# A change to a kernel

A Trainium2 kernel in Tile for eight cores. Each change is traced through the code before it is run; then its result is given, and at the end why.

## The inputs

From the reference program:

~~~python
D_MODEL = 2048
BATCH = 1
SEQ = 256
DEPTH = 1
HEAD_DIM = 128
A_HEADS = 4
A_WIDTH = A_HEADS * HEAD_DIM
A_BLOCK = 256
A_TOPK = 3
A_QCHUNK = 32
RPE_BUCKETS = 32
RPE_MAX_DIST = 128
B_HEADS = 4
B_DK = 128
B_DV = 256
B_KWIDTH = B_HEADS * B_DK
B_VWIDTH = B_HEADS * B_DV
B_LOWRANK = 16
B_GATE_NORM = 16.0
B_CHUNK = 64
C_GROUPS = 4
C_GROUP_DIM = 128
C_WIDTH = C_GROUPS * C_GROUP_DIM
C_CHUNK = 128
N_BRANCH = 3
D_FF = 4 * D_MODEL
EPS = 1e-6
NEG_INF = -1e30
IN_WIDTHS = (A_WIDTH, A_WIDTH, A_WIDTH, B_KWIDTH, B_KWIDTH, B_VWIDTH, B_VWIDTH, B_LOWRANK, C_WIDTH, C_WIDTH, D_MODEL, D_MODEL, D_MODEL)
IN_WIDTH = sum(IN_WIDTHS)
kernel_name = "hybrid_moba_gla_gmlp_block"
_first_inputs = setup_float32
_narrow_inputs = setup_float32
~~~

The reference program's inputs, by name, type and shape, before any split over the cores:

~~~text
x: bfloat16 [1, 256, 2048]
rpe_table: bfloat16 [32, 4]
norm1_g: bfloat16 [1, 2048]
w_in: bfloat16 [1, 2048, 11792]
q_norm_g: bfloat16 [1, 128]
k_norm_g: bfloat16 [1, 128]
gla_lr_w: bfloat16 [1, 16, 512]
gla_lr_b: bfloat16 [1, 512]
gla_out_g: bfloat16 [1, 256]
sg_ln_g: bfloat16 [1, 512]
sg_ln_b: bfloat16 [1, 512]
sg_w: bfloat16 [1, 4, 128, 128]
sg_b: bfloat16 [1, 4, 128]
w_br_a: bfloat16 [1, 512, 2048]
w_br_b: bfloat16 [1, 1024, 2048]
w_br_c: bfloat16 [1, 512, 2048]
w_o: bfloat16 [1, 2048, 2048]
norm2_g: bfloat16 [1, 2048]
w_ff1: bfloat16 [1, 2048, 8192]
w_ff2: bfloat16 [1, 8192, 2048]
~~~

## The kernel

This version passes the check below. Parts that the changes do not touch are left out, as marked.

~~~python
import contextlib
import math
import numpy as np
import concourse.bass as bass
from concourse import mybir
BF = mybir.dt.bfloat16
F32 = mybir.dt.float32
ACT = mybir.ActivationFunctionType
OP = mybir.AluOpType
AX = mybir.AxisListType
EPS = 1e-6
NEG = -1e30
GROUP = [list(range(8))]
C8 = ("core_a", "core_b", "hbm")
def input_shard_spec():
    return {
        "w_br_a": (None, None, C8),
        "w_br_b": (None, None, C8),
        "w_br_c": (None, None, C8),
        "w_o": (None, None, C8),
        "norm2_g": (None, C8),
        "w_ff1": (None, None, C8),
        "w_ff2": (None, None, C8),
    }
def _bias_basis():
    j = np.arange(512)
    dist = 255 - j
    n = np.maximum(dist, 0)
    nf = np.maximum(n, 1).astype(np.float32)
    large = 16 + (np.log(nf / np.float32(16)) / np.float32(math.log(8.0)) * np.float32(16)).astype(np.int32)
    large = np.minimum(large, 31)
    bucket = np.where(n < 16, n, large)
    basis = np.zeros((33, 512), np.float32)
    valid = dist >= 0
    basis[bucket[valid], j[valid]] = 1.0
    basis[32, ~valid] = NEG
    return basis
def kernel(tc, ins, outs):
# ... lines 39 to 41 left out
    spid = nc.sync.partition_id()
    w_in = ins["w_in"][0].rearrange("(k p) c -> p k c", p=128)
    c_ident = nc.inline_tensor(np.eye(128, dtype=np.float32), name="c_ident")
    c_basis = nc.inline_tensor(_bias_basis(), name="c_basis")
    s = np.arange(128)[:, None]
    t = np.arange(128)[None, :]
    gmask = ((s <= t) & (s // 64 == t // 64)).astype(np.float32)
    cmask = (s <= t).astype(np.float32)
    c_gmask = nc.inline_tensor(gmask, name="c_gmask")
    c_cmask = nc.inline_tensor(cmask, name="c_cmask")
    scr = nc.dram_tensor("bias_scr", [2, 128, 512], BF)
    with contextlib.ExitStack() as st:
        K = st.enter_context(tc.sbuf_pool(name="keep", bufs=1))
        PG = st.enter_context(tc.psum_pool(name="pg", bufs=2))
        PT = st.enter_context(tc.psum_pool(name="pt", bufs=2))
        PM = st.enter_context(tc.psum_pool(name="pm", bufs=4))
        def mmt(w=512):
            return PM.tile([128, 512], F32, name="mm")
        def gt_():
            return PG.tile([128, 512], F32, name="gg")
        def trt():
            return PT.tile([128, 8, 128], BF, name="tr")
        wbr = K.tile([128, 16, 256], BF, name="wbr")
        wo = K.tile([128, 16, 256], BF, name="wo")
        w1 = K.tile([128, 16, 1024], BF, name="w1")
        w2 = K.tile([128, 64, 256], BF, name="w2")
        gth = K.tile([128, 6, 256], BF, name="gth")
        ypay = K.tile([128, 512], BF, name="ypay")
        yall = K.tile([128, 8, 512], BF, name="yall")
        mpay = K.tile([128, 512], BF, name="mpay")
        mall = K.tile([128, 8, 512], BF, name="mall")
        hpay = K.tile([128, 512], BF, name="hpay")
        hall = K.tile([128, 8, 512], BF, name="hall")
        xo = K.tile([128, 2, 256], BF, name="xo")
        xoT = K.tile([128, 2, 256], F32, name="xoT")
        g2 = K.tile([128, 2], F32, name="g2")
        g2h = K.tile([128, 2], F32, name="g2h")
        hrow = K.tile([128, 2, 256], F32, name="hrow")
        ssq = K.tile([128, 2], F32, name="ssq")
        ident = K.tile([128, 128], BF, name="ident")
        identf = K.tile([128, 128], F32, name="identf")
        mhalf = K.tile([128, 2], F32, name="mhalf")
        nc.vector.memset(mhalf[:], -0.5)
        def rsq(ap):
            nc.gpsimd.tensor_tensor(out=ap, in0=ap, in1=mhalf[:, 0:ap.shape[1]], op=OP.pow)
        with tc.collective(replica_groups=GROUP, shared_outs=[yall[:], mall[:], hall[:]], sems=3) as cc:
            with tc.sbuf_pool(name="early", bufs=1) as E:
                pre = contextlib.ExitStack()
                X = pre.enter_context(tc.sbuf_pool(name="pre", bufs=1))
                x = X.tile([128, 2, 2048], BF, name="x")
                g1 = X.tile([128, 2048], BF, name="g1")
                xT = E.tile([128, 16, 256], BF, name="xT")
                wbuf = E.tile([128, 16, 1024], BF, name="wbuf")
                wg = E.tile([128, 3, 16, 256], BF, name="wg")
                rstd = E.tile([128, 2], F32, name="rstd")
                rbc = E.tile([128, 256], F32, name="rbc")
                xv = ins["x"][0].rearrange("(t p) d -> p t d", p=128)
                for i in range(2):
                    nc.sync.dma_start(out=x[:, i, :], in_=xv[:, i, :])
                nc.gpsimd.dma_start(out=identf[:], in_=c_ident[:, :])
                nc.scalar.dma_start(out=g1[:], in_=ins["norm1_g"][0:1, :].to_broadcast([128, 2048]))
                nc.vector.tensor_copy(ident[:], identf[:])
                ss = E.tile([128, 2], F32, name="ss")
                rb = E.tile([128, 2, 128], F32, name="rb")
                for i in range(2):
                    nc.scalar.activation(out=w2[:, 56:64, :].rearrange("p a b -> p (a b)"), in_=x[:, i, :], func=ACT.Square, accum_out=ss[:, i:i + 1])
                    xg = X.tile([128, 2048], BF, name=f"xg{i}")
                    nc.vector.tensor_tensor(out=xg[:], in0=x[:, i, :], in1=g1[:], op=OP.mult)
                    for b in range(2):
# ... lines 111 to 114 left out
                        if b == 0:
                            nc.vector.tensor_copy(xT[:, 0:8, i * 128:(i + 1) * 128], ps[:])
                        else:
                            nc.scalar.copy(xT[:, 8:16, i * 128:(i + 1) * 128], ps[:])
# ... lines 119 to 126 left out
                def gates():
                    for gi in range(3):
                        off = 5648 + 2048 * gi
                        nc.sync.dma_start(out=wg[:, gi], in_=w_in[:, :, bass.ds(spid * 256 + off, 256)])
                    for gi in range(3):
                        for j in range(2):
                            ps = gt_()
                            for k in range(16):
                                nc.tensor.matmul(ps[:, 0:256], lhsT=wg[:, gi, k, j * 128:(j + 1) * 128], rhs=xT[:, k, :], start=(k == 0), stop=(k == 15))
                            gl = E.tile([128, 256], F32, name="gl", bufs=2)
                            nc.vector.tensor_tensor(out=gl[:], in0=ps[:, 0:256], in1=rbc[:], op=OP.mult)
                            nc.scalar.activation(out=gth[:, gi * 2 + j, :], in_=gl[:], func=ACT.Tanh, scale=0.5)
                def load_wbr():
                    nc.sync.dma_start(out=wbr[:, 0:4], in_=ins["w_br_a"][0].rearrange("(k p) c -> p k c", p=128))
                    nc.sync.dma_start(out=wbr[:, 4:12], in_=ins["w_br_b"][0].rearrange("(k p) c -> p k c", p=128))
                    nc.sync.dma_start(out=wbr[:, 12:16], in_=ins["w_br_c"][0].rearrange("(k p) c -> p k c", p=128))
                def arm_b(A):
                    h = spid // 2
# ... lines 145 to 147 left out
                    nc.sync.dma_start(out=wlr, in_=w_in[:, :, 4608:4624])
                    nc.sync.dma_start(out=wk, in_=w_in[:, :, bass.ds(h * 128 + 2048, 128)])
                    nc.sync.dma_start(out=wq, in_=w_in[:, :, bass.ds(h * 128 + 1536, 128)])
                    nc.sync.dma_start(out=wv, in_=w_in[:, :, bass.ds(h * 256 + 2560, 256)])
                    nc.sync.dma_start(out=wr, in_=w_in[:, :, bass.ds(h * 256 + 3584, 256)])
                    lrw = A.tile([16, 128], BF, name="lrw")
                    nc.sync.dma_start(out=lrw[:], in_=ins["gla_lr_w"][0][:, bass.ds(h * 128, 128)])
                    lrb16 = A.tile([128, 1], BF, name="lrb16")
                    nc.sync.dma_start(out=lrb16[:], in_=ins["gla_lr_b"][0, bass.ds(h * 128, 128)].rearrange("(p o) -> p o", o=1))
                    ong = A.tile([128, 256], BF, name="ong")
                    nc.scalar.dma_start(out=ong[:], in_=ins["gla_out_g"][0:1, :].to_broadcast([128, 256]))
                    gm = A.tile([128, 128], F32, name="gm")
                    nc.scalar.dma_start(out=gm[:], in_=c_gmask[:, :])
                    gmi = A.tile([128, 128], mybir.dt.uint32, name="gmi")
                    nc.vector.tensor_copy(gmi[:], gm[:])
                    lrb = A.tile([128, 1], F32, name="lrb")
                    nc.vector.tensor_copy(lrb[:], lrb16[:])
                    rmask = A.tile([128, 4, 64], F32, name="rmask")
                    nc.gpsimd.memset(rmask[:], 1.0)
                    nc.gpsimd.memset(rmask[:, :, 0:1], 0.0)
                    qz = A.tile([128, 3, 128], BF, name="qz")
                    nc.gpsimd.memset(qz[:], 0.0)
                    a_sb = A.tile([128, 2, 128], BF, name="a_sb")
# ... lines 171 to 174 left out
                    lrT = A.tile([16, 256], BF, name="lrT")
# ... lines 176 to 181 left out
                    az = A.tile([128, 256], F32, name="az")
                    mz = A.tile([128, 256], F32, name="mz")
# ... lines 184 to 188 left out
                    bc = A.tile([128, 256], F32, name="bc")
                    nc.vector.tensor_tensor_scan(out=bc[:], data0=rmask[:].rearrange("p a b -> p (a b)"), data1=mz[:], initial=0.0, op0=OP.mult, op1=OP.add)
                    ep = A.tile([128, 256], F32, name="ep")
                    en = A.tile([128, 256], F32, name="en")
                    ed = A.tile([128, 256], F32, name="ed")
# ... lines 194 to 198 left out
                    epr = A.tile([128, 256], F32, name="epr")
# ... lines 200 to 202 left out
                    kinv = A.tile([128, 256], BF, name="kinv")
                    kend = A.tile([128, 256], BF, name="kend")
                    qd = A.tile([128, 256], BF, name="qd")
# ... lines 206 to 217 left out
                    kes = A.tile([128, 2, 128], BF, name="kes")
# ... lines 219 to 224 left out
                    v = A.tile([128, 2, 256], BF, name="v")
# ... lines 226 to 230 left out
                    S = []
                    for c in range(3):
# ... lines 233 to 235 left out
                        sc = A.tile([128, 256], BF, name=f"S{c}")
# ... lines 237 to 243 left out
                    rs = A.tile([128, 2, 256], F32, name="rs")
                    rl = A.tile([128, 2, 256], F32, name="rl")
                    hr = A.tile([128, 2], F32, name="hr")
# ... lines 247 to 254 left out
                    oss = A.tile([128, 2], F32, name="oss")
                    yb = A.tile([128, 2, 256], BF, name="yb")
                    for i in range(2):
# ... lines 258 to 264 left out
                        oj = A.tile([128, 256], F32, name="oj")
# ... lines 266 to 273 left out
                def arm_a(A):
                    a = spid // 4
                    wq, wk, wv = wbuf[:, :, 0:256], wbuf[:, :, 256:512], wbuf[:, :, 512:768]
                    nc.sync.dma_start(out=wq, in_=w_in[:, :, bass.ds(a * 256, 256)])
                    nc.sync.dma_start(out=wk, in_=w_in[:, :, bass.ds(a * 256 + 512, 256)])
                    nc.sync.dma_start(out=wv, in_=w_in[:, :, bass.ds(a * 256 + 1024, 256)])
                    tab = A.tile([33, 2], BF, name="tab")
                    nc.vector.memset(tab[:], 1.0)
                    nc.sync.dma_start(out=tab[0:32, :], in_=ins["rpe_table"][:, bass.ds(a * 2, 2)])
                    basis = A.tile([33, 512], BF, name="basis")
                    nc.gpsimd.dma_start(out=basis[:], in_=c_basis[:, :])
                    tabb = A.tile([33, 2, 128], BF, name="tabb")
                    nc.vector.tensor_copy(tabb[:], tab[:].rearrange("p (h o) -> p h o", o=1).to_broadcast([33, 2, 128]))
                    rrs = A.tile([128, 2, 512], BF, name="rrs")
# ... lines 288 to 292 left out
                    bias = A.tile([128, 2, 2, 256], BF, name="bias")
# ... lines 294 to 296 left out
                    qg16 = A.tile([128, 2], BF, name="qg16")
                    nc.scalar.dma_start(out=qg16[:, 0:1], in_=ins["q_norm_g"][0, :].rearrange("(p o) -> p o", o=1))
                    nc.scalar.dma_start(out=qg16[:, 1:2], in_=ins["k_norm_g"][0, :].rearrange("(p o) -> p o", o=1))
                    qkg = A.tile([128, 1], F32, name="qkg")
                    qgf = A.tile([128, 2], F32, name="qgf")
                    nc.vector.tensor_copy(qgf[:], qg16[:])
                    nc.vector.tensor_scalar(out=qkg[:], in0=qgf[:, 0:1], scalar1=qgf[:, 1:2], scalar2=128 ** -0.5, op0=OP.mult, op1=OP.mult)
                    r2 = A.tile([128, 2], F32, name="r2")
                    nc.vector.tensor_tensor(out=r2[:], in0=rstd[:], in1=rstd[:], op=OP.mult)
                    nc.vector.tensor_scalar(out=r2[:], in0=r2[:], scalar1=1.0 / 128, scalar2=None, op0=OP.mult)
                    qkT = A.tile([128, 2, 2, 256], BF, name="qkT")
                    qs = A.tile([128, 2, 4], F32, name="qs")
                    for qi, w in ((0, wq), (1, wk)):
                        pq = mmt()
                        for i in range(2):
                            for k in range(16):
                                nc.tensor.matmul(pq[:, i * 256:(i + 1) * 256], lhsT=xT[:, k, i * 128:(i + 1) * 128], rhs=w[:, k, :], start=(k == 0), stop=(k == 15))
                            for hh in range(2):
                                qj = A.tile([128, 128], F32, name="qj")
# ... lines 316 to 320 left out
                            qn = A.tile([128, 2, 128], BF, name="qn", bufs=2)
# ... lines 322 to 330 left out
                    v = A.tile([128, 2, 256], BF, name="va")
# ... lines 332 to 336 left out
                    pT = A.tile([128, 2, 3, 128], BF, name="pT")
                    for hh in range(2):
                        for i in range(2):
# ... lines 340 to 342 left out
                            sc = A.tile([128, 256], F32, name="sc", bufs=2)
                            mx = A.tile([128, 2], F32, name="mx", bufs=2)
                            nc.vector.tensor_tensor(out=sc[:, 0:n], in0=pc[:, 0:n], in1=bias[:, i, hh, 0:n], op=OP.add)
                            nc.vector.tensor_reduce(out=mx[:, 0:1], in_=sc[:, 0:n], axis=AX.X, op=OP.max, negate=True)
                            p = A.tile([128, 256], BF, name="p", bufs=2)
# ... lines 348 to 360 left out
                def arm_c(A):
                    half = pid // 4
                    wv, wu = wbuf[:, :, 0:512], wbuf[:, :, 512:1024]
                    for b in range(2):
                        nc.sync.dma_start(out=wv[:, 8 * b:8 * b + 8], in_=w_in[:, 8 * b:8 * b + 8, 5136:5648])
                    for b in range(2):
                        nc.sync.dma_start(out=wu[:, 8 * b:8 * b + 8], in_=w_in[:, 8 * b:8 * b + 8, 4624:5136])
                    xc = A.tile([128, 16, 128], BF, name="xc")
                    nc.vector.tensor_copy(xc[:], xT[:, :, bass.ds(half * 128, 128)])
                    rc = A.tile([128, 1], F32, name="rc")
                    nc.vector.tensor_copy(rc[:], rstd[:, bass.ds(half, 1)])
                    rbcc = A.tile([128, 128], F32, name="rbcc")
                    nc.vector.tensor_copy(rbcc[:], rbc[:, bass.ds(half * 128, 128)])
                    lng = A.tile([128, 512], BF, name="lng")
                    lnb = A.tile([128, 512], BF, name="lnb")
                    sgb = A.tile([128, 512], BF, name="sgb")
                    sgw = A.tile([128, 4, 128], BF, name="sgw")
                    nc.scalar.dma_start(out=lng[:], in_=ins["sg_ln_g"][0:1, :].to_broadcast([128, 512]))
                    nc.scalar.dma_start(out=lnb[:], in_=ins["sg_ln_b"][0:1, :].to_broadcast([128, 512]))
                    nc.scalar.dma_start(out=sgb[:], in_=ins["sg_b"].rearrange("o g t -> o (g t)").to_broadcast([128, 512]))
                    nc.scalar.dma_start(out=sgw[:], in_=ins["sg_w"][0].rearrange("g t s -> t g s"))
                    cm = A.tile([128, 128], F32, name="cm")
                    nc.gpsimd.dma_start(out=cm[:], in_=c_cmask[:, :])
                    cmi = A.tile([128, 128], mybir.dt.uint16, name="cmi")
                    nc.vector.tensor_copy(cmi[:], cm[:])
                    wT = A.tile([128, 4, 128], BF, name="wT")
                    nc.vector.memset(wT[:], 0.0)
                    pt = trt()
                    for g in range(4):
                        nc.tensor.transpose(pt[:, g, :], sgw[:, g, :], ident[:])
                    for g in range(4):
                        nc.vector.copy_predicated(out=wT[:, g, :], mask=cmi[:], data=pt[:, g, :])
                    pv = mmt()
                    for k in range(16):
                        nc.tensor.matmul(pv[:], lhsT=xc[:, k, :], rhs=wv[:, k, :], start=(k == 0), stop=(k == 15))
                    gv = A.tile([128, 512], F32, name="gv")
                    mu = A.tile([128, 4], F32, name="mu")
                    nc.scalar.activation(out=gv[:], in_=pv[:], func=ACT.Gelu_apprx_tanh, scale=rc[:], accum_out=mu[:, 0:1])
                    nc.vector.tensor_scalar(out=mu[:, 1:2], in0=mu[:, 0:1], scalar1=-1.0 / 512, scalar2=None, op0=OP.mult)
                    gj = A.tile([128, 512], F32, name="gj")
                    nc.scalar.activation(out=gj[:], in_=gv[:], func=ACT.Square, bias=mu[:, 1:2], accum_out=mu[:, 2:3])
                    nc.vector.tensor_scalar(out=mu[:, 2:3], in0=mu[:, 2:3], scalar1=1.0 / 512, scalar2=EPS, op0=OP.mult, op1=OP.add)
                    rsq(mu[:, 2:3])
                    nc.vector.tensor_scalar(out=gv[:], in0=gv[:], scalar1=mu[:, 1:2], scalar2=mu[:, 2:3], op0=OP.add, op1=OP.mult)
                    nc.vector.tensor_tensor(out=gv[:], in0=gv[:], in1=lng[:], op=OP.mult)
                    vl = A.tile([128, 512], BF, name="vl")
                    nc.vector.tensor_tensor(out=vl[:], in0=gv[:], in1=lnb[:], op=OP.add)
                    pu = mmt()
                    for g in range(4):
                        for k in range(16):
                            nc.tensor.matmul(pu[:, g * 128:(g + 1) * 128], lhsT=wu[:, k, g * 128:(g + 1) * 128], rhs=xc[:, k, :], start=(k == 0), stop=(k == 15))
                    ul = A.tile([128, 4, 128], F32, name="ul")
                    nc.vector.tensor_tensor(out=ul[:], in0=pu[:].rearrange("p (g t) -> p g t", g=4), in1=rbcc[:].rearrange("p (o t) -> p o t", o=1).to_broadcast([128, 4, 128]), op=OP.mult)
                    nc.scalar.activation(out=ul[:], in_=ul[:], func=ACT.Gelu_apprx_tanh)
                    pm = mmt()
                    for g in range(4):
                        nc.tensor.matmul(pm[:, g * 128:(g + 1) * 128], lhsT=vl[:, g * 128:(g + 1) * 128], rhs=wT[:, g, :], start=True, stop=True)
                    mx = A.tile([128, 512], F32, name="mxc")
                    nc.vector.tensor_tensor(out=mx[:], in0=pm[:], in1=sgb[:], op=OP.add)
                    nc.vector.tensor_tensor(out=ypay[:], in0=mx[:], in1=ul[:].rearrange("p g t -> p (g t)"), op=OP.mult)
                with tc.If(pid % 2 == 1) as odd:
                    with tc.If(pid % 4 == 1) as isa:
                        with tc.sbuf_pool(name="arma", bufs=1) as A:
# ... lines 424 to 426 left out
                    with isa.Else():
                        with tc.sbuf_pool(name="armc", bufs=1) as A:
# ... lines 429 to 431 left out
                with odd.Else():
                    with tc.sbuf_pool(name="armb", bufs=1) as A:
# ... lines 434 to 438 left out
            nc.sync.dma_start(out=wo[:], in_=ins["w_o"][0].rearrange("(k p) c -> p k c", p=128))
            nc.sync.dma_start(out=xo[:], in_=ins["x"][0].rearrange("(t p) d -> p t d", p=128)[:, :, bass.ds(spid * 256, 256)])
            g2b = K.tile([128, 2], BF, name="g2b")
            nc.sync.dma_start(out=g2b[:], in_=ins["norm2_g"][0, :].rearrange("(j p) -> p j", p=128))
            nc.vector.tensor_copy(g2[:], g2b[:])
# ... lines 444 to 450 left out
            w1v = ins["w_ff1"][0].rearrange("(k p) c -> p k c", p=128)
            for b in range(8):
                nc.sync.dma_start(out=w1[:, 2 * b:2 * b + 2], in_=w1v[:, 2 * b:2 * b + 2])
            w2v = ins["w_ff2"][0].rearrange("(r p) c -> p r c", p=128)
            for b in range(8):
                nc.sync.dma_start(out=w2[:, 8 * b:8 * b + 8], in_=w2v[:, 8 * b:8 * b + 8])
            def ya(i):
                return yall[:, 1 + 4 * (i // 2), (i % 2) * 256:(i % 2) * 256 + 256]
            def yb_(i):
                return yall[:, 2 * (i // 2), (i % 2) * 256:(i % 2) * 256 + 256]
            def yc(g):
                return yall[:, 3:8:4, g * 128:(g + 1) * 128]
            with tc.sbuf_pool(name="mid", bufs=1) as M:
                for j in range(2):
                    cols = slice(j * 128, (j + 1) * 128)
                    acc = None
                    for gi, src, base, n in ((0, ya, 0, 4), (2, yc, 12, 4), (1, yb_, 4, 8)):
# ... lines 468 to 473 left out
                        m = M.tile([128, 256], F32, name=f"m{gi}", bufs=2)
# ... lines 475 to 477 left out
                        else:
                            dst = mpay[:, j * 256:(j + 1) * 256] if gi == 1 else m[:]
                            nc.vector.tensor_tensor(out=dst, in0=acc[:], in1=m[:], op=OP.add)
                            acc = m
                inc = cc.remote_dma_broadcast_einops(mall[:], mpay[:], remote_sem=cc.sems[1], repeat="R p f -> S p R f")
                cc.wait_inc(cc.sems[1], inc, acquire=[mall[:]])
                for j in range(2):
                    ps = mmt()
                    for k in range(16):
                        nc.tensor.matmul(ps[:, 0:256], lhsT=wo[:, k, j * 128:(j + 1) * 128], rhs=mall[:, k // 2, (k % 2) * 256:(k % 2) * 256 + 256], start=(k == 0), stop=(k == 15))
                    nc.vector.scalar_tensor_tensor(out=hpay[:, j * 256:(j + 1) * 256], in0=ps[:, 0:256], scalar=g2h[:, j:j + 1], in1=xoT[:, j, :], op0=OP.mult, op1=OP.add)
                inc = cc.remote_dma_broadcast_einops(hall[:], hpay[:], remote_sem=cc.sems[2], repeat="R p f -> S p R f")
                cc.wait_inc(cc.sems[2], inc, acquire=[hall[:]])
                for i in range(2):
                    ps = mmt()
                    for k in range(16):
                        c0 = (k % 2) * 256 + i * 128
                        nc.tensor.matmul(ps[:, 0:256], lhsT=mall[:, k // 2, c0:c0 + 128], rhs=wo[:, k, :], start=(k == 0), stop=(k == 15))
                    nc.vector.scalar_tensor_tensor(out=hrow[:, i, :], in0=ps[:, 0:256], scalar=0.5, in1=xo[:, i, :], op0=OP.mult, op1=OP.add)
                    hj = M.tile([128, 256], F32, name="hj")
                    nc.scalar.activation(out=hj[:], in_=hrow[:, i, :], func=ACT.Square, accum_out=ssq[:, i:i + 1])
        with tc.sbuf_pool(name="late", bufs=1) as L:
            NP = 4
            apay = [L.tile([128, 516 if q == 0 else 512], BF, name=f"ap{q}") for q in range(NP)]
            aall = [L.tile([128, 8, 516 if q == 0 else 512], BF, name=f"aa{q}") for q in range(NP)]
            fpay = L.tile([128, 2, 256], BF, name="fpay")
            fall = [L.tile([128, 8, 256], BF, name=f"fall{i}") for i in range(2)]
            tot = L.tile([128, 2], F32, name="tot")
            with tc.collective(replica_groups=GROUP, shared_outs=[a[:] for a in aall] + [f[:] for f in fall], sems=NP + 2) as cc:
                nc.vector.tensor_copy(apay[0][:, 512:514], ssq[:])
                nc.vector.tensor_tensor(out=apay[0][:, 514:516], in0=ssq[:], in1=apay[0][:, 512:514], op=OP.subtract)
                for q in range(NP):
                    for mm in range(2):
                        m = q * 2 + mm
                        ps = mmt()
                        for k in range(16):
                            nc.tensor.matmul(ps[:, 0:256], lhsT=w1[:, k, m * 128:(m + 1) * 128], rhs=hall[:, k // 2, (k % 2) * 256:(k % 2) * 256 + 256], start=(k == 0), stop=(k == 15))
                        rl = L.tile([128, 256], F32, name="rl", bufs=2)
                        nc.scalar.activation(out=rl[:], in_=ps[:, 0:256], func=ACT.Relu)
                        nc.vector.tensor_tensor(out=apay[q][:, mm * 256:(mm + 1) * 256], in0=rl[:], in1=rl[:], op=OP.mult)
                    inc = cc.remote_dma_broadcast_einops(aall[q][:], apay[q][:], remote_sem=cc.sems[q], repeat="R p f -> S p R f")
                    cc.wait_inc(cc.sems[q], inc, acquire=[aall[q][:]])
                tot4 = L.tile([128, 4], F32, name="tot4")
# ... lines 521 to 525 left out
                for q in range(NP):
                    seq = [(r, mm, i) for r in range(8) for mm in range(2) for i in range(2)]
                    if q == NP - 1:
                        seq.sort(key=lambda z: z[2])
                    for r, mm, i in seq:
# ... lines 531 to 540 left out
~~~

## The check

Each version is built for the chip and then run in the instruction-level simulator with its race detector on. The run must end, and the outputs must be finite and agree with the reference within bounds. A version can fail by a data race, a semaphore race, a deadlock, NaN or inf, wrong values, a read of memory that it has not written, or a refusal by the build. The simulator fills memory that was never written with NaN and refuses most reads of bytes that still belong to an earlier tile. Tile gives a tile its slot at its first write; tiles of one tag take their slots in the order in which the code first writes them, while other ready work may be reordered; a deadlock over slots is found when the kernel is built.

## Change 1, to the kernel above

~~~diff
--- before.py
+++ after.py
@@ -41,16 +41,21 @@
     pid = nc.partition_id()
     spid = nc.sync.partition_id()
     w_in = ins["w_in"][0].rearrange("(k p) c -> p k c", p=128)
-    c_ident = nc.inline_tensor(np.eye(128, dtype=np.float32), name="c_ident")
     c_basis = nc.inline_tensor(_bias_basis(), name="c_basis")
-    s = np.arange(128)[:, None]
-    t = np.arange(128)[None, :]
-    gmask = ((s <= t) & (s // 64 == t // 64)).astype(np.float32)
-    cmask = (s <= t).astype(np.float32)
-    c_gmask = nc.inline_tensor(gmask, name="c_gmask")
-    c_cmask = nc.inline_tensor(cmask, name="c_cmask")
     scr = nc.dram_tensor("bias_scr", [2, 128, 512], BF)
+    DEP = mybir.DependencyInfo(mybir.DependencyClass.Sync, mybir.DependencyReason.DATA)
+    chain = []
+    holds = []
+    def load(dst, src):
+        d = nc.sync.dma_start(out=dst, in_=src)
+        for w in holds:
+            tc.add_manual_dep(d.ins, w, DEP, reason="load behind exchange")
+        holds.clear()
+        if len(chain) >= 4:
+            tc.add_manual_dep(d.ins, chain[-4], DEP, reason="bounded loads in flight")
+        chain.append(d.ins.name)
     with contextlib.ExitStack() as st:
+        st.enter_context(tc.manual_schedule(engines={mybir.EngineType.SP}))
         K = st.enter_context(tc.sbuf_pool(name="keep", bufs=1))
         PG = st.enter_context(tc.psum_pool(name="pg", bufs=2))
         PT = st.enter_context(tc.psum_pool(name="pt", bufs=2))
@@ -69,9 +74,9 @@
         ypay = K.tile([128, 512], BF, name="ypay")
         yall = K.tile([128, 8, 512], BF, name="yall")
         mpay = K.tile([128, 512], BF, name="mpay")
-        mall = K.tile([128, 8, 512], BF, name="mall")
+        mall = [K.tile([128, 8, 256], BF, name=f"mall{j}") for j in range(2)]
         hpay = K.tile([128, 512], BF, name="hpay")
-        hall = K.tile([128, 8, 512], BF, name="hall")
+        hall = [K.tile([128, 8, 256], BF, name=f"hall{j}") for j in range(2)]
         xo = K.tile([128, 2, 256], BF, name="xo")
         xoT = K.tile([128, 2, 256], F32, name="xoT")
         g2 = K.tile([128, 2], F32, name="g2")
@@ -84,7 +89,16 @@
         nc.vector.memset(mhalf[:], -0.5)
         def rsq(ap):
             nc.gpsimd.tensor_tensor(out=ap, in0=ap, in1=mhalf[:, 0:ap.shape[1]], op=OP.pow)
-        with tc.collective(replica_groups=GROUP, shared_outs=[yall[:], mall[:], hall[:]], sems=3) as cc:
+        ones = K.tile([128, 128], F32, name="ones")
+        nc.gpsimd.memset(ones[:], 1.0)
+        nc.gpsimd.affine_select(out=identf[:], in_=ones[:], pattern=[[-1, 128]], compare_op=OP.is_equal, fill=0.0, base=0, channel_multiplier=1)
+        nc.vector.tensor_copy(ident[:], identf[:])
+        warm = K.tile([128, 512], BF, name="warm")
+        nc.vector.memset(warm[:], 0.0)
+        wps = PG.tile([128, 512], F32, name="gg")
+        for _ in range(9):
+            nc.tensor.matmul(wps[:], lhsT=warm[:, 0:128], rhs=warm[:], start=True, stop=True)
+        with tc.collective(replica_groups=GROUP, shared_outs=[yall[:]] + [m[:] for m in mall] + [m[:] for m in hall], sems=5) as cc:
             with tc.sbuf_pool(name="early", bufs=1) as E:
                 pre = contextlib.ExitStack()
                 X = pre.enter_context(tc.sbuf_pool(name="pre", bufs=1))
@@ -96,26 +110,27 @@
                 rstd = E.tile([128, 2], F32, name="rstd")
                 rbc = E.tile([128, 256], F32, name="rbc")
                 xv = ins["x"][0].rearrange("(t p) d -> p t d", p=128)
+                nc.scalar.dma_start(out=g1[:], in_=ins["norm1_g"][0:1, :].to_broadcast([128, 2048]))
                 for i in range(2):
-                    nc.sync.dma_start(out=x[:, i, :], in_=xv[:, i, :])
-                nc.gpsimd.dma_start(out=identf[:], in_=c_ident[:, :])
-                nc.scalar.dma_start(out=g1[:], in_=ins["norm1_g"][0:1, :].to_broadcast([128, 2048]))
-                nc.vector.tensor_copy(ident[:], identf[:])
+                    load(x[:, i, :], xv[:, i, :])
                 ss = E.tile([128, 2], F32, name="ss")
                 rb = E.tile([128, 2, 128], F32, name="rb")
                 for i in range(2):
                     nc.scalar.activation(out=w2[:, 56:64, :].rearrange("p a b -> p (a b)"), in_=x[:, i, :], func=ACT.Square, accum_out=ss[:, i:i + 1])
                     xg = X.tile([128, 2048], BF, name=f"xg{i}")
-                    nc.vector.tensor_tensor(out=xg[:], in0=x[:, i, :], in1=g1[:], op=OP.mult)
+                    for b in range(2):
+                        hs = slice(b * 1024, (b + 1) * 1024)
+                        nc.vector.tensor_tensor(out=xg[:, hs], in0=x[:, i, hs], in1=g1[:, hs], op=OP.mult)
                     for b in range(2):
                         ps = trt()
                         for k in range(8):
                             kk = b * 8 + k
                             nc.tensor.transpose(ps[:, k, :], xg[:, kk * 128:(kk + 1) * 128], ident[:])
-                        if b == 0:
-                            nc.vector.tensor_copy(xT[:, 0:8, i * 128:(i + 1) * 128], ps[:])
+                        dst = xT[:, 8 * b:8 * b + 8, i * 128:(i + 1) * 128]
+                        if i == 1 and b == 1:
+                            nc.scalar.copy(dst, ps[:])
                         else:
-                            nc.scalar.copy(xT[:, 8:16, i * 128:(i + 1) * 128], ps[:])
+                            nc.vector.tensor_copy(dst, ps[:])
                     nc.vector.tensor_scalar(out=rstd[:, i:i + 1], in0=ss[:, i:i + 1], scalar1=1.0 / 2048, scalar2=EPS, op0=OP.mult, op1=OP.add)
                     rsq(rstd[:, i:i + 1])
                     nc.vector.tensor_copy(rb[:, i, :], rstd[:, i:i + 1].to_broadcast([128, 128]))
@@ -127,7 +142,8 @@
                 def gates():
                     for gi in range(3):
                         off = 5648 + 2048 * gi
-                        nc.sync.dma_start(out=wg[:, gi], in_=w_in[:, :, bass.ds(spid * 256 + off, 256)])
+                        for b in range(4):
+                            load(wg[:, gi, 4 * b:4 * b + 4], w_in[:, 4 * b:4 * b + 4, bass.ds(spid * 256 + off, 256)])
                     for gi in range(3):
                         for j in range(2):
                             ps = gt_()
@@ -137,29 +153,30 @@
                             nc.vector.tensor_tensor(out=gl[:], in0=ps[:, 0:256], in1=rbc[:], op=OP.mult)
                             nc.scalar.activation(out=gth[:, gi * 2 + j, :], in_=gl[:], func=ACT.Tanh, scale=0.5)
                 def load_wbr():
-                    nc.sync.dma_start(out=wbr[:, 0:4], in_=ins["w_br_a"][0].rearrange("(k p) c -> p k c", p=128))
-                    nc.sync.dma_start(out=wbr[:, 4:12], in_=ins["w_br_b"][0].rearrange("(k p) c -> p k c", p=128))
-                    nc.sync.dma_start(out=wbr[:, 12:16], in_=ins["w_br_c"][0].rearrange("(k p) c -> p k c", p=128))
+                    for n, base, cnt in (("w_br_a", 0, 4), ("w_br_c", 12, 4), ("w_br_b", 4, 8)):
+                        for b in range(cnt // 4):
+                            load(wbr[:, base + 4 * b:base + 4 * b + 4], ins[n][0].rearrange("(k p) c -> p k c", p=128)[:, 4 * b:4 * b + 4])
                 def arm_b(A):
+                    chain.clear()
                     h = spid // 2
                     wlr = wbuf[:, :, 0:16]
                     wk, wq = wbuf[:, :, 16:144], wbuf[:, :, 144:272]
                     wv, wr = wbuf[:, :, 272:528], wbuf[:, :, 528:784]
-                    nc.sync.dma_start(out=wlr, in_=w_in[:, :, 4608:4624])
-                    nc.sync.dma_start(out=wk, in_=w_in[:, :, bass.ds(h * 128 + 2048, 128)])
-                    nc.sync.dma_start(out=wq, in_=w_in[:, :, bass.ds(h * 128 + 1536, 128)])
-                    nc.sync.dma_start(out=wv, in_=w_in[:, :, bass.ds(h * 256 + 2560, 256)])
-                    nc.sync.dma_start(out=wr, in_=w_in[:, :, bass.ds(h * 256 + 3584, 256)])
+                    load(wlr, w_in[:, :, 4608:4624])
                     lrw = A.tile([16, 128], BF, name="lrw")
                     nc.sync.dma_start(out=lrw[:], in_=ins["gla_lr_w"][0][:, bass.ds(h * 128, 128)])
                     lrb16 = A.tile([128, 1], BF, name="lrb16")
                     nc.sync.dma_start(out=lrb16[:], in_=ins["gla_lr_b"][0, bass.ds(h * 128, 128)].rearrange("(p o) -> p o", o=1))
+                    for w, off, n in ((wk, 2048, 128), (wq, 1536, 128), (wv, 2560, 256), (wr, 3584, 256)):
+                        for b in range(4):
+                            load(w[:, 4 * b:4 * b + 4, :], w_in[:, 4 * b:4 * b + 4, bass.ds(h * n + off, n)])
                     ong = A.tile([128, 256], BF, name="ong")
-                    nc.scalar.dma_start(out=ong[:], in_=ins["gla_out_g"][0:1, :].to_broadcast([128, 256]))
-                    gm = A.tile([128, 128], F32, name="gm")
-                    nc.scalar.dma_start(out=gm[:], in_=c_gmask[:, :])
+                    nc.gpsimd.dma_start(out=ong[:], in_=ins["gla_out_g"][0:1, :].to_broadcast([128, 256]))
+                    gm = A.tile([128, 2, 64], F32, name="gm")
+                    nc.gpsimd.affine_select(out=gm[:].rearrange("p a b -> p (a b)"), in_=ones[:], pattern=[[1, 128]], compare_op=OP.is_ge, fill=0.0, base=0, channel_multiplier=-1)
+                    nc.gpsimd.affine_select(out=gm[:, 1, :], in_=gm[:, 1, :], pattern=[[0, 64]], compare_op=OP.is_ge, fill=0.0, base=-64, channel_multiplier=1)
                     gmi = A.tile([128, 128], mybir.dt.uint32, name="gmi")
-                    nc.vector.tensor_copy(gmi[:], gm[:])
+                    nc.vector.tensor_copy(gmi[:], gm[:].rearrange("p a b -> p (a b)"))
                     lrb = A.tile([128, 1], F32, name="lrb")
                     nc.vector.tensor_copy(lrb[:], lrb16[:])
                     rmask = A.tile([128, 4, 64], F32, name="rmask")
@@ -272,11 +289,12 @@
                             nc.tensor.transpose(pt[:, j, :], yb[:, i, j * 128:(j + 1) * 128], ident[:])
                         nc.vector.tensor_copy(ypay[:].rearrange("p (j t) -> p j t", j=2)[:, :, i * 128:(i + 1) * 128], pt[:, 0:2, :])
                 def arm_a(A):
+                    chain.clear()
                     a = spid // 4
                     wq, wk, wv = wbuf[:, :, 0:256], wbuf[:, :, 256:512], wbuf[:, :, 512:768]
-                    nc.sync.dma_start(out=wq, in_=w_in[:, :, bass.ds(a * 256, 256)])
-                    nc.sync.dma_start(out=wk, in_=w_in[:, :, bass.ds(a * 256 + 512, 256)])
-                    nc.sync.dma_start(out=wv, in_=w_in[:, :, bass.ds(a * 256 + 1024, 256)])
+                    for w, off in ((wq, 0), (wk, 512), (wv, 1024)):
+                        for b in range(4):
+                            load(w[:, 4 * b:4 * b + 4, :], w_in[:, 4 * b:4 * b + 4, bass.ds(a * 256 + off, 256)])
                     tab = A.tile([33, 2], BF, name="tab")
                     nc.vector.memset(tab[:], 1.0)
                     nc.sync.dma_start(out=tab[0:32, :], in_=ins["rpe_table"][:, bass.ds(a * 2, 2)])
@@ -295,8 +313,8 @@
                         n = 128 * (i + 1)
                         nc.gpsimd.dma_start(out=bias[:, i, :, 0:n], in_=bass.AP(tensor=scr, offset=255 - 128 * i, ap=[[511, 128], [128 * 512, 2], [1, n]]))
                     qg16 = A.tile([128, 2], BF, name="qg16")
-                    nc.scalar.dma_start(out=qg16[:, 0:1], in_=ins["q_norm_g"][0, :].rearrange("(p o) -> p o", o=1))
-                    nc.scalar.dma_start(out=qg16[:, 1:2], in_=ins["k_norm_g"][0, :].rearrange("(p o) -> p o", o=1))
+                    nc.gpsimd.dma_start(out=qg16[:, 0:1], in_=ins["q_norm_g"][0, :].rearrange("(p o) -> p o", o=1))
+                    nc.gpsimd.dma_start(out=qg16[:, 1:2], in_=ins["k_norm_g"][0, :].rearrange("(p o) -> p o", o=1))
                     qkg = A.tile([128, 1], F32, name="qkg")
                     qgf = A.tile([128, 2], F32, name="qgf")
                     nc.vector.tensor_copy(qgf[:], qg16[:])
@@ -359,12 +377,12 @@
                         nc.tensor.matmul(py[:, 128:256], lhsT=v[:, 1, vs], rhs=pT[:, hh, 2, :], start=False, stop=True)
                         nc.scalar.copy(ypay[:, hh * 256:(hh + 1) * 256], py[:, 0:256])
                 def arm_c(A):
+                    chain.clear()
                     half = pid // 4
                     wv, wu = wbuf[:, :, 0:512], wbuf[:, :, 512:1024]
-                    for b in range(2):
-                        nc.sync.dma_start(out=wv[:, 8 * b:8 * b + 8], in_=w_in[:, 8 * b:8 * b + 8, 5136:5648])
-                    for b in range(2):
-                        nc.sync.dma_start(out=wu[:, 8 * b:8 * b + 8], in_=w_in[:, 8 * b:8 * b + 8, 4624:5136])
+                    for w, off in ((wv, 5136), (wu, 4624)):
+                        for b in range(8):
+                            load(w[:, 2 * b:2 * b + 2], w_in[:, 2 * b:2 * b + 2, off:off + 512])
                     xc = A.tile([128, 16, 128], BF, name="xc")
                     nc.vector.tensor_copy(xc[:], xT[:, :, bass.ds(half * 128, 128)])
                     rc = A.tile([128, 1], F32, name="rc")
@@ -375,12 +393,12 @@
                     lnb = A.tile([128, 512], BF, name="lnb")
                     sgb = A.tile([128, 512], BF, name="sgb")
                     sgw = A.tile([128, 4, 128], BF, name="sgw")
-                    nc.scalar.dma_start(out=lng[:], in_=ins["sg_ln_g"][0:1, :].to_broadcast([128, 512]))
-                    nc.scalar.dma_start(out=lnb[:], in_=ins["sg_ln_b"][0:1, :].to_broadcast([128, 512]))
-                    nc.scalar.dma_start(out=sgb[:], in_=ins["sg_b"].rearrange("o g t -> o (g t)").to_broadcast([128, 512]))
-                    nc.scalar.dma_start(out=sgw[:], in_=ins["sg_w"][0].rearrange("g t s -> t g s"))
+                    nc.gpsimd.dma_start(out=lng[:], in_=ins["sg_ln_g"][0:1, :].to_broadcast([128, 512]))
+                    nc.gpsimd.dma_start(out=lnb[:], in_=ins["sg_ln_b"][0:1, :].to_broadcast([128, 512]))
+                    nc.gpsimd.dma_start(out=sgb[:], in_=ins["sg_b"].rearrange("o g t -> o (g t)").to_broadcast([128, 512]))
+                    nc.gpsimd.dma_start(out=sgw[:], in_=ins["sg_w"][0].rearrange("g t s -> t g s"))
                     cm = A.tile([128, 128], F32, name="cm")
-                    nc.gpsimd.dma_start(out=cm[:], in_=c_cmask[:, :])
+                    nc.gpsimd.affine_select(out=cm[:], in_=ones[:], pattern=[[1, 128]], compare_op=OP.is_ge, fill=0.0, base=0, channel_multiplier=-1)
                     cmi = A.tile([128, 128], mybir.dt.uint16, name="cmi")
                     nc.vector.tensor_copy(cmi[:], cm[:])
                     wT = A.tile([128, 4, 128], BF, name="wT")
@@ -420,26 +438,38 @@
                     nc.vector.tensor_tensor(out=ypay[:], in0=mx[:], in1=ul[:].rearrange("p g t -> p (g t)"), op=OP.mult)
                 with tc.If(pid % 2 == 1) as odd:
                     with tc.If(pid % 4 == 1) as isa:
-                        with tc.sbuf_pool(name="arma", bufs=1) as A:
+                        with tc.sbuf_pool(name="arma", bufs=1, reuse_waits="tile") as A:
                             arm_a(A)
                             gates()
                             load_wbr()
                     with isa.Else():
-                        with tc.sbuf_pool(name="armc", bufs=1) as A:
+                        with tc.sbuf_pool(name="armc", bufs=1, reuse_waits="tile") as A:
                             arm_c(A)
                             gates()
                             load_wbr()
                 with odd.Else():
-                    with tc.sbuf_pool(name="armb", bufs=1) as A:
+                    with tc.sbuf_pool(name="armb", bufs=1, reuse_waits="tile") as A:
                         arm_b(A)
                         gates()
                         load_wbr()
             inc = cc.remote_dma_broadcast_einops(yall[:], ypay[:], remote_sem=cc.sems[0], repeat="R p f -> S p R f")
             cc.wait_inc(cc.sems[0], inc, acquire=[yall[:]])
-            nc.sync.dma_start(out=wo[:], in_=ins["w_o"][0].rearrange("(k p) c -> p k c", p=128))
+            chain.clear()
+            g2b = K.tile([128, 2], BF, name="g2b")
             nc.sync.dma_start(out=xo[:], in_=ins["x"][0].rearrange("(t p) d -> p t d", p=128)[:, :, bass.ds(spid * 256, 256)])
-            g2b = K.tile([128, 2], BF, name="g2b")
             nc.sync.dma_start(out=g2b[:], in_=ins["norm2_g"][0, :].rearrange("(j p) -> p j", p=128))
+            w1v = ins["w_ff1"][0].rearrange("(k p) c -> p k c", p=128)
+            w2v = ins["w_ff2"][0].rearrange("(r q m p) c -> p r q m c", p=128, q=4, m=2)
+            w2s = w2[:].rearrange("p (r q m) c -> p r q m c", q=4, m=2)
+            def load_w1(q):
+                for b in range(4):
+                    load(w1[:, 4 * b:4 * b + 4, q * 256:(q + 1) * 256], w1v[:, 4 * b:4 * b + 4, q * 256:(q + 1) * 256])
+            def load_w2(q):
+                for b in range(4):
+                    rr = slice(4 * (b // 2), 4 * (b // 2) + 4)
+                    load(w2s[:, rr, q, b % 2], w2v[:, rr, q, b % 2])
+            for b in range(4):
+                load(wo[:, 4 * b:4 * b + 4], ins["w_o"][0].rearrange("(k p) c -> p k c", p=128)[:, 4 * b:4 * b + 4])
             nc.vector.tensor_copy(g2[:], g2b[:])
             nc.vector.tensor_scalar(out=g2h[:], in0=g2[:], scalar1=0.5, scalar2=None, op0=OP.mult)
             pt = trt()
@@ -448,18 +478,13 @@
                     nc.tensor.transpose(pt[:, j * 2 + i, :], xo[:, i, j * 128:(j + 1) * 128], ident[:])
             for j in range(2):
                 nc.vector.tensor_scalar(out=xoT[:, j, :], in0=pt[:, j * 2:j * 2 + 2, :].rearrange("p a b -> p (a b)"), scalar1=g2[:, j:j + 1], scalar2=None, op0=OP.mult)
-            w1v = ins["w_ff1"][0].rearrange("(k p) c -> p k c", p=128)
-            for b in range(8):
-                nc.sync.dma_start(out=w1[:, 2 * b:2 * b + 2], in_=w1v[:, 2 * b:2 * b + 2])
-            w2v = ins["w_ff2"][0].rearrange("(r p) c -> p r c", p=128)
-            for b in range(8):
-                nc.sync.dma_start(out=w2[:, 8 * b:8 * b + 8], in_=w2v[:, 8 * b:8 * b + 8])
             def ya(i):
                 return yall[:, 1 + 4 * (i // 2), (i % 2) * 256:(i % 2) * 256 + 256]
             def yb_(i):
                 return yall[:, 2 * (i // 2), (i % 2) * 256:(i % 2) * 256 + 256]
             def yc(g):
                 return yall[:, 3:8:4, g * 128:(g + 1) * 128]
+            mlast = []
             with tc.sbuf_pool(name="mid", bufs=1) as M:
                 for j in range(2):
                     cols = slice(j * 128, (j + 1) * 128)
@@ -477,22 +502,31 @@
                             acc = m
                         else:
                             dst = mpay[:, j * 256:(j + 1) * 256] if gi == 1 else m[:]
-                            nc.vector.tensor_tensor(out=dst, in0=acc[:], in1=m[:], op=OP.add)
+                            last = nc.vector.tensor_tensor(out=dst, in0=acc[:], in1=m[:], op=OP.add)
                             acc = m
-                inc = cc.remote_dma_broadcast_einops(mall[:], mpay[:], remote_sem=cc.sems[1], repeat="R p f -> S p R f")
-                cc.wait_inc(cc.sems[1], inc, acquire=[mall[:]])
+                    mlast.append(last)
+                load_w1(0)
                 for j in range(2):
-                    ps = mmt()
-                    for k in range(16):
-                        nc.tensor.matmul(ps[:, 0:256], lhsT=wo[:, k, j * 128:(j + 1) * 128], rhs=mall[:, k // 2, (k % 2) * 256:(k % 2) * 256 + 256], start=(k == 0), stop=(k == 15))
-                    nc.vector.scalar_tensor_tensor(out=hpay[:, j * 256:(j + 1) * 256], in0=ps[:, 0:256], scalar=g2h[:, j:j + 1], in1=xoT[:, j, :], op0=OP.mult, op1=OP.add)
-                inc = cc.remote_dma_broadcast_einops(hall[:], hpay[:], remote_sem=cc.sems[2], repeat="R p f -> S p R f")
-                cc.wait_inc(cc.sems[2], inc, acquire=[hall[:]])
+                    inc = cc.remote_dma_broadcast_einops(mall[j][:], mpay[:, j * 256:(j + 1) * 256], remote_sem=cc.sems[1 + j], repeat="R p f -> S p R f")
+                    cc.wait_inc(cc.sems[1 + j], inc, acquire=[mall[j][:]])
+                holds.append(mlast[1].ins.name)
+                load_w1(1)
+                pso = [mmt() for _ in range(2)]
+                for jj in range(2):
+                    for j in range(2):
+                        for r in range(8):
+                            nc.tensor.matmul(pso[j][:, 0:256], lhsT=wo[:, 2 * r + jj, j * 128:(j + 1) * 128], rhs=mall[jj][:, r, :], start=(jj == 0 and r == 0), stop=(jj == 1 and r == 7))
+                for j in range(2):
+                    hl = nc.vector.scalar_tensor_tensor(out=hpay[:, j * 256:(j + 1) * 256], in0=pso[j][:, 0:256], scalar=g2h[:, j:j + 1], in1=xoT[:, j, :], op0=OP.mult, op1=OP.add)
+                    inc = cc.remote_dma_broadcast_einops(hall[j][:], hpay[:, j * 256:(j + 1) * 256], remote_sem=cc.sems[3 + j], repeat="R p f -> S p R f")
+                    cc.wait_inc(cc.sems[3 + j], inc, acquire=[hall[j][:]])
+                holds.append(hl.ins.name)
+                load_w1(2)
+                load_w1(3)
                 for i in range(2):
                     ps = mmt()
                     for k in range(16):
-                        c0 = (k % 2) * 256 + i * 128
-                        nc.tensor.matmul(ps[:, 0:256], lhsT=mall[:, k // 2, c0:c0 + 128], rhs=wo[:, k, :], start=(k == 0), stop=(k == 15))
+                        nc.tensor.matmul(ps[:, 0:256], lhsT=mall[k % 2][:, k // 2, i * 128:(i + 1) * 128], rhs=wo[:, k, :], start=(k == 0), stop=(k == 15))
                     nc.vector.scalar_tensor_tensor(out=hrow[:, i, :], in0=ps[:, 0:256], scalar=0.5, in1=xo[:, i, :], op0=OP.mult, op1=OP.add)
                     hj = M.tile([128, 256], F32, name="hj")
                     nc.scalar.activation(out=hj[:], in_=hrow[:, i, :], func=ACT.Square, accum_out=ssq[:, i:i + 1])
@@ -506,28 +540,33 @@
             with tc.collective(replica_groups=GROUP, shared_outs=[a[:] for a in aall] + [f[:] for f in fall], sems=NP + 2) as cc:
                 nc.vector.tensor_copy(apay[0][:, 512:514], ssq[:])
                 nc.vector.tensor_tensor(out=apay[0][:, 514:516], in0=ssq[:], in1=apay[0][:, 512:514], op=OP.subtract)
+                pcur = None
                 for q in range(NP):
+                    pss = [mmt() for _ in range(2)]
+                    seq = [(mm, jj, r) for mm in range(2) for jj in range(2) for r in range(8)]
+                    if q == 0:
+                        seq.sort(key=lambda z: (z[1], z[0]))
+                    for mm, jj, r in seq:
+                        m = q * 2 + mm
+                        nc.tensor.matmul(pss[mm][:, 0:256], lhsT=w1[:, 2 * r + jj, m * 128:(m + 1) * 128], rhs=hall[jj][:, r, :], start=(jj == 0 and r == 0), stop=(jj == 1 and r == 7))
                     for mm in range(2):
-                        m = q * 2 + mm
-                        ps = mmt()
-                        for k in range(16):
-                            nc.tensor.matmul(ps[:, 0:256], lhsT=w1[:, k, m * 128:(m + 1) * 128], rhs=hall[:, k // 2, (k % 2) * 256:(k % 2) * 256 + 256], start=(k == 0), stop=(k == 15))
                         rl = L.tile([128, 256], F32, name="rl", bufs=2)
-                        nc.scalar.activation(out=rl[:], in_=ps[:, 0:256], func=ACT.Relu)
-                        nc.vector.tensor_tensor(out=apay[q][:, mm * 256:(mm + 1) * 256], in0=rl[:], in1=rl[:], op=OP.mult)
+                        nc.scalar.activation(out=rl[:], in_=pss[mm][:, 0:256], func=ACT.Relu)
+                        al = nc.vector.tensor_tensor(out=apay[q][:, mm * 256:(mm + 1) * 256], in0=rl[:], in1=rl[:], op=OP.mult)
                     inc = cc.remote_dma_broadcast_einops(aall[q][:], apay[q][:], remote_sem=cc.sems[q], repeat="R p f -> S p R f")
                     cc.wait_inc(cc.sems[q], inc, acquire=[aall[q][:]])
+                    load_w2(q)
                 tot4 = L.tile([128, 4], F32, name="tot4")
                 nc.vector.tensor_reduce(out=tot4[:], in_=aall[0][:, :, 512:516].rearrange("p r t -> p t r"), axis=AX.X, op=OP.add)
                 nc.vector.tensor_tensor(out=tot[:], in0=tot4[:, 0:2], in1=tot4[:, 2:4], op=OP.add)
                 nc.vector.tensor_scalar(out=tot[:], in0=tot[:], scalar1=1.0 / 2048, scalar2=EPS, op0=OP.mult, op1=OP.add)
                 nc.vector.reciprocal(out=tot[:], in_=tot[:])
                 pf = [gt_() for _ in range(2)]
-                for q in range(NP):
-                    seq = [(r, mm, i) for r in range(8) for mm in range(2) for i in range(2)]
-                    if q == NP - 1:
-                        seq.sort(key=lambda z: z[2])
-                    for r, mm, i in seq:
+                for qs in ((0,), (1,), (2, 3)):
+                    seq = [(q, r, mm, i) for q in qs for r in range(8) for mm in range(2) for i in range(2)]
+                    if len(qs) == 2:
+                        seq.sort(key=lambda z: z[3])
+                    for q, r, mm, i in seq:
                         first = q == 0 and r == 0 and mm == 0
                         last = q == NP - 1 and r == 7 and mm == 1
                         nc.tensor.matmul(pf[i][:, 0:256], lhsT=aall[q][:, r, mm * 256 + i * 128:mm * 256 + i * 128 + 128], rhs=w2[:, r * 8 + q * 2 + mm, :], start=first, stop=last)
~~~

### Trace

1. The diff, in order.
 - Header: `c_ident`, `c_gmask`, `c_cmask` go; `load`, `chain`, `holds` and a manual order for SP arrive.
 - keep: `mall`, `hall` become two [128,8,256] tiles each; `ones`, `warm` are new; `identf` comes from `affine_select`; nine matmuls go into a `gg` bank; `sems=5`.
 - Prologue: x through `load`, `xg` in halves, copies redistributed.
 - gates, load_wbr, arms: loads cut up; masks built on GpSimd; small DMAs moved to the gpsimd queue; arm pools get `reuse_waits="tile"`.
 - After the arms: `chain.clear()`, wo in four, w1 by q, w2 by q through `w2s`.
 - mid: two `mall` and two `hall` exchanges, `pso` pair, `holds`.
 - late: `pss` pair, `load_w2(q)`, final matmuls as (0),(1),(2,3).

2. Do the constructed constants equal the removed ones? Identity: pattern -1, channel multiplier 1, so p - j is compared with 0; equal keeps 1, else 0. Row 5 has its one at column 5. `cm`: j - p >= 0 keeps 1, so s <= t, the old `cmask`. `gm` first gets the same triangle; then `gm[:, 1, :]` (columns 64 to 127) is kept where p - 64 >= 0. For s=10, t=70 it becomes 0; for s=70, t=80 it stays 1. That is `gmask`. `ones` is memset before any of these reads. All operands are SBUF on GpSimd, which is legal. The second select reads bytes the first wrote; each GpSimd core serves its own partitions, and Tile tracks the tile. The printed readers of `gm` and `cm` are the `gmi` and `cmi` copies.

3. Warm-up: `warm` is memset, `wps[:]` is [128,512] F32, one 2 KiB bank, and every matmul has start=True. No one reads it. Banks: pg 2, pt 2 (8*128*2 = 2048 bytes each), pm 4, total 8. Writers are all TensorE, in order. The next `gg` tiles come after these matmuls release the slot.

4. Space. Does the growth of 512 + 1024 bytes fit? Tiles are padded to 32 bytes per partition.
 keep: wbr 8192, wo 8192, w1 32768, w2 32768, gth 3072, ypay/mpay/hpay 3072, yall 8192, mall 8192, hall 8192, xo 1024, xoT 2048, hrow 2048, ident 256, identf 512, five small tiles 160, which is 118688; with the two new, 120224.
 early: xT 8192, wbuf 32768, wg 24576, rbc 1024, rb 1024, gl 2048, two small 64, which is 69696. Sum 189920.
 pre: x 8192, g1 4096, xg0 and xg1 8192, which is 20480; total 210400.
 armb, printed tiles: lrw 256, ong 512, gm 512, gmi 512, rmask 1024, qz 768, a_sb 512, lrT 512, seven F32 rows 7168, kinv/kend/qd 1536, kes 512, v 1024, S 1536, rs and rl 4096, yb 1024, oj 1024, four small 128, which is 22656; total 212576.
 The Trainium skill's SBUF page gives 224 minus 16, about 208 KiB, so about 212,800. The margin is a little over 200 bytes, tight but inside. armc adds about 19.8 KiB and fits. Undeclared tiles in the left-out lines of arm_b cannot be counted.

5. `load`: can its dependencies form a cycle? Each points from the new DMA back to the fourth previous, an earlier SP instruction. Trip five of wk waits on trip one. `chain.clear()` stands at the start of each arm and again after the If blocks, so no name from another branch is used. SP now issues in program order, so each SP instruction must need nothing from a later SP one. arm_b: wlr, lrw, lrb16, weights, wg, wbr; consumers follow. arm_a: weights, tab, then wg and wbr; its left-out lines are not judged. No forward need is printed.

6. `holds`: `mlast[1]` is the DVE add for j=1, gi=1, needing yall, wbr and the M tiles. The first load of `load_w1(1)` waits on it. yall's exchange and wbr precede it. `hl` is the hpay write for j=1; it needs `pso`, thus `mall`, `wo`, `g2h`, `xoT`, and their DMAs precede `load_w1(2)` in the code. The hall exchanges are also written before it, so whichever queue issues them, the order of the code has no cycle.

7. Do cut-up loads cover everything? wk/wq: `h*128+2048`, `h*128+1536`; wv/wr: `h*256+2560`, `h*256+3584`, as before, in four k blocks of four. arm_c: eight blocks of two. wbr: a at 0 to 3, c at 12 to 15, b at 4 to 11. wg: four per gi. w1: q columns q*256 to q*256+255, all 16 k. w2: row r*1024+q*256+m*128+p goes to slot r*8+q*2+m; b=0 gives r 0–3, m 0; b=3 gives r 4–7, m 1. The last read, r=7, q=3, mm=1, slot 63, is written by `load_w2(3)`. The Square scratch in `w2[:, 56:64, :]` overlaps r=7 loads; both are accesses to one tile, and Tile orders the write after.

8. Split exchange: `mall[j][:, r]` holds core r's columns j*256, formerly `mall[:, r, j*256:]`. Old k = 2r+j. `pso` uses `wo[:, 2r+jj]` with `mall[jj][:, r]`: same pairing. Row form: `mall[k % 2][:, k // 2, i*128...]`, same. Payload is [128,256], destination [128,8,256], shape agrees. Semaphores: 0 for yall, 1 and 2 for mall, 3 and 4 for hall: five, each with one exchange, so no wait can be met by another's increments. Does the j=1 hpay write race with the j=0 broadcast? Columns 256–511 against 0–255: disjoint.

9. Accumulation. `pso[0]`, `pso[1]` are open together but are two tiles, so two banks. Start at jj=0,r=0, stop at jj=1,r=7; a `first_mm` clears only its own bank, by the skill's PSUM page. `pss`: for q=0 the order is jj0/mm0, jj0/mm1, jj1/mm0, jj1/mm1; each bank starts once. Four `mm` slots hold two pairs, first written in order 0 then 1.

10. Final loop: `pf[i]`, start at q=0,r=0,mm=0. For (2,3) the stable sort puts i=0 with q=2 then q=3, and its last is r=7,mm=1,q=3; then i=1. All 64 products per i are present. `aall[q]` is acquired by its own semaphore. The left-out tail is unchanged by the diff.

11. Prologue: xg halves cover columns 0–1023 and 1024–2047, and the transposes read 128-column blocks inside. Three of four xT copies are on VectorE, reading PSUM, legal. `xc`, gates and arms read xT after all four. The moved DMAs keep their destinations; SWDGE may do plain copies.

12. Arm pools reuse the bytes of the earlier pool with per-tile waits. Is a stale reader left unguarded? The x, g1, xg readers are tracked accesses; how the option works is not shown here, and no line shows a missing wait.

13. Weighing: no certain fault appears. The riskiest points are armb's margin of a little over 200 bytes, closed for the printed tiles by the sum in step 4, and the held w1 loads on an ordered SP queue, closed by `holds.append` following every producer. The forecast is a pass, with the residue on space or builder refusal.

Verdict before the run: it passes the check (chance of passing: 77 in 100).

### Result

The version passed the check.

## Why change 1 passed

A near version deadlocked:

~~~text
concourse.bass_interp.DeadlockException: Deadlock detected!
Core 0, ins I-236, BassTileConditionalBlock from kernel.py::436 deadlocked waiting for instruction I-949, InstDMACopy from kernel.py::50 to complete in instruction I-236
Core 0, ins I-236, BassTileConditionalBlock from kernel.py::436 deadlocked waiting for instruction I-951, InstDMACopy from kernel.py::50 to complete in instruction I-236
Core 0, ins I-1343, BassTilePoolBoundary (release boundary of pool early) from kernel.py::102 deadlocked waiting for instruction I-1048, InstTensorTensor from kernel.py::216 to complete in instruction I-1343
[cut]
~~~

From that version to this one:

~~~diff
--- before.py
+++ after.py
@@ -158,4 +158,5 @@
                             load(wbr[:, base + 4 * b:base + 4 * b + 4], ins[n][0].rearrange("(k p) c -> p k c", p=128)[:, 4 * b:4 * b + 4])
                 def arm_b(A):
+                    chain.clear()
                     h = spid // 2
                     wlr = wbuf[:, :, 0:16]
@@ -289,4 +290,5 @@
                         nc.vector.tensor_copy(ypay[:].rearrange("p (j t) -> p j t", j=2)[:, :, i * 128:(i + 1) * 128], pt[:, 0:2, :])
                 def arm_a(A):
+                    chain.clear()
                     a = spid // 4
                     wq, wk, wv = wbuf[:, :, 0:256], wbuf[:, :, 256:512], wbuf[:, :, 512:768]
@@ -376,4 +378,5 @@
                         nc.scalar.copy(ypay[:, hh * 256:(hh + 1) * 256], py[:, 0:256])
                 def arm_c(A):
+                    chain.clear()
                     half = pid // 4
                     wv, wu = wbuf[:, :, 0:512], wbuf[:, :, 512:1024]
@@ -464,5 +467,6 @@
             def load_w2(q):
                 for b in range(4):
-                    load(w2s[:, 2 * b:2 * b + 2, q], w2v[:, 2 * b:2 * b + 2, q])
+                    rr = slice(4 * (b // 2), 4 * (b // 2) + 4)
+                    load(w2s[:, rr, q, b % 2], w2v[:, rr, q, b % 2])
             for b in range(4):
                 load(wo[:, 4 * b:4 * b + 4], ins["w_o"][0].rearrange("(k p) c -> p k c", p=128)[:, 4 * b:4 * b + 4])
~~~

The easiest break is the chain of manual dependencies. `load` adds a Sync dependency on `chain[-4]`, the name of an earlier DMA, and Python fills `chain` while tracing one branch after another. `chain.clear()` at the head of `arm_a`, `arm_b` and `arm_c`, and again after the exchange of `yall`, keeps every name inside the block that issues it.

The near version lacks the three clears in the arms. There the first loads of an arm take names from code traced outside it. For `arm_a` these are the two x loads of the prologue, named from its third load on because of `len(chain) >= 4`; they run on every core and do no harm. For `arm_c` and then `arm_b` they are the last four loads of the branch traced before, which end in `load_wbr`. The cores choose one arm by `pid`, so a sibling's loads are never issued on that core. A conditional block is scheduled as one unit, and line 436 of the near version is `with tc.If(pid % 2 == 1) as odd:`, from which all three arms hang.

The message fits: `BassTileConditionalBlock` I-236 waits for I-949 and I-951, both `InstDMACopy` from the `load` line, "to complete in instruction I-236", the block itself. Which arm owns I-949 and I-951 is not printed; loads of a sibling arm are likely. The wait of the `early` pool boundary on I-1048 is likely a consequence. The `load_w2` hunk also differs; it recuts which rows each DMA covers, and its names lie after the join.

On a chip. No chip run of this version is shown, and a pass in the simulator leaves that open.

The trace in hindsight. The forecast was right. Step 5 decided it: it named the clears in each arm and after the If blocks, and concluded that no name from another branch is used. It did not say that a foreign name would hang the conditional block.

The sum in step 4 holds: its keep terms come to 118688, the five small tiles being `g2`, `g2h`, `ssq`, `mhalf` and `g2b`, and the margin over the printed tiles is a little over 200 bytes. Its "armc adds about 19.8 KiB" is false: the printed tiles of `arm_c` come to 19776 bytes, which is 19.3 KiB, and they still fit. Step 5 is false where it says "Trip five of wk waits on trip one": wk is loaded in four trips, and the load that waits on its first is the first of wq. The total of step 4 rested on left-out lines of `arm_b`; the build settles that doubt, and the pass settles step 12's about `reuse_waits`, in the simulator only.

To carry over. When a kernel chains DMAs by recorded instruction names, check at every conditional arm, and after the join, that the list is emptied, so that no dependency names an instruction traced in another arm.
